# Delta-rule attention, convolution and feed-forward layer, prefill plus eight decode rows

A Trainium2 kernel in Tile, and a series of changes to it. Each change is traced through the code, then its result is given.

The kernel runs 1024 prefill columns and eight decode columns through a gated delta rule with eight heads, a convolution branch, gates and a feed-forward part. Work for a head is split into generators such as `delta_a`, `delta_b` and `decode`; the main loop spawns them and interleaves them at their `yield` lines. The tensor engine is under `manual_schedule` and keeps the traced order, while waits between engines and slots of tagged tiles are worked out by the scheduler. Many matmul results of the head work pass through `trp()`, which draws on three slots of 512 fp32 columns, one PSUM bank each. `decode` normalises a key and a query per batch row, multiplies both by the state `Sb`, forms `vn` and `od`, spreads `vn` through DRAM into `vb`, and updates `Sb`.

## The inputs

The reference program's inputs, by name, type and shape:

~~~text
x_prompt: float32 [1, 1024, 1024]
x_sample: float32 [8, 1, 1024]
state_delta: float32 [1, 8, 8, 128, 128]
state_qkv_conv: float32 [1, 8, 3, 3072]
state_conf_conv: float32 [1, 8, 30, 512]
state_ffn_conv: float32 [1, 8, 2, 5632]
norm_mix_w: float32 [1, 1024]
w_in: float32 [1, 1024, 7184]
conv_qkv_w: float32 [1, 4, 3072]
a_log: float32 [1, 8]
dt_bias: float32 [1, 8]
delta_norm_w: float32 [1, 128]
w_o_delta: float32 [1, 1024, 1024]
conf_conv_w: float32 [1, 31, 512]
conf_conv_b: float32 [1, 512]
conf_ln_w: float32 [1, 512]
conf_ln_b: float32 [1, 512]
w_o_conf: float32 [1, 512, 1024]
w_out: float32 [1, 1024, 1024]
norm_ffn_w: float32 [1, 1024]
w_up: float32 [1, 1024, 5632]
ffn_conv_w: float32 [1, 3, 5632]
ffn_conv_b: float32 [1, 5632]
w_down: float32 [1, 2816, 1024]
norm_final_w: float32 [1024]
~~~

## The kernel

This version passes the check below. Parts that the changes do not touch are left out, as marked.

~~~python
from contextlib import ExitStack
import numpy as np
import concourse.bass as bass
import concourse.tile as tile
from concourse import mybir
F32 = mybir.dt.float32
F32R = mybir.dt.float32r
I32 = mybir.dt.int32
AF = mybir.ActivationFunctionType
ALU = mybir.AluOpType
PSUM = bass.MemoryType.PSUM
DRAM = bass.MemoryType.DRAM
P = 128
D = 1024
KT = D // P
T = 1024
NB = 8
NT = T + NB
TH = 344
NTH = 3
NH = 8
NC = T // P
HB = 32
CONF = 512
CI = CONF // P
CW = 31
SC = 4
FF = 2816
NF = FF // P
FW = 3
EPS = 1e-6
Q = NT // 4
HB2 = 2 * Q
KH = KT // 2
FH = NF // 2
MAGIC = 1597463007.0
ZP = 3
QS = float(P) ** -0.5
C_ID = 0
C_TRI = 128
C_X0 = 256
C_MEAN = C_X0 + 256
C_N = C_MEAN + 128
C_MID = C_N
C_SUF = C_MID + 128
C_ALL = C_SUF + 128
IN_SHAPES = dict(
# ... lines 48 to 54 left out
OUT_SHAPES = dict(
# ... lines 56 to 58 left out
def body(tc, I, O):
    nc = tc.nc
    top = ExitStack()
    R = dict(reuse_waits="tile")
    def mul(out, a, b):
        nc.vector.tensor_tensor(out=out, in0=a, in1=b, op=ALU.mult)
    def add(out, a, b):
        nc.vector.tensor_tensor(out=out, in0=a, in1=b, op=ALU.add)
    def sub(out, a, b):
        nc.vector.tensor_tensor(out=out, in0=a, in1=b, op=ALU.subtract)
    def stt(out, a, s, b, op0, op1):
        nc.vector.scalar_tensor_tensor(out=out, in0=a, scalar=s, in1=b, op0=op0, op1=op1)
    def split(hi, lo, x):
        nc.scalar.copy(hi, x)
        sub(lo, x, hi.bitcast(F32))
    with top:
        top.enter_context(tc.manual_schedule(engines={mybir.EngineType.PE}))
        dram = top.enter_context(tc.tile_pool(name="dram", bufs=1, space=DRAM))
        cp = top.enter_context(tc.tile_pool(name="const", bufs=1, side="left", **R))
        wst, ast, mst = ExitStack(), ExitStack(), ExitStack()
        wp = wst.enter_context(tc.tile_pool(name="wp", bufs=2, side="left", **R))
        ap = ast.enter_context(tc.tile_pool(name="act", bufs=1, side="left", **R))
        mmp = mst.enter_context(tc.tile_pool(name="mmp", bufs=2, space=PSUM, **R))
        const = cp.tile([P, C_N], F32, name="const")
        ident = const[:, C_ID:C_ID + P]
        ones = cp.tile([P, P], F32, name="ones")
# ... lines 85 to 88 left out
        nrm = cp.tile([P, 3, KT], F32, name="nrm")
        th = [(t * TH, TH, TH if t < 2 else T - 2 * TH) for t in range(NTH)]
        def rsqrt(out, x, pool, shape, iters=3):
            t = pool.tile(shape, F32, tag="rs_t", name="rs_t")
            nc.vector.tensor_scalar(out=out.bitcast(I32), in0=x.bitcast(I32), scalar1=-0.5, scalar2=MAGIC,
                                    op0=ALU.mult, op1=ALU.add)
            for _ in range(iters):
                mul(t, out, out)
                stt(t, t, -0.5, x, ALU.mult, ALU.mult)
                stt(out, t, 1.5, out, ALU.add, ALU.mult)
# ... lines 99 to 114 left out
        def load_w(src, pool, htag="whi", ltag="wlo", bufs=3):
            kt = src.shape[1]
            hi = pool.tile([P, kt, P], F32R, tag=htag, name="whi", bufs=bufs)
            lo = pool.tile([P, kt, P], F32R, tag=ltag, name="wlo", bufs=bufs)
            return split_w(src, hi, lo)
        def split_w(src, hi, lo):
            kt = src.shape[1]
            for k in range(0, kt, 4):
                raw = wp.tile([P, 4, P], F32, tag="wraw", name="wraw")
                nc.sync.dma_start(raw, src[:, k:k + 4, :])
                nc.scalar.copy(hi[:, k:k + 4], raw)
                weng["e"].tensor_tensor(out=lo[:, k:k + 4], in0=raw, in1=hi[:, k:k + 4].bitcast(F32), op=ALU.subtract)
            return hi, lo
        def next_w():
            while wstate["i"] < wstate["n"] and len(wstate["ready"]) < 3:
                wstate["ready"].append(load_w(wlist[wstate["i"]], wp))
                wstate["i"] += 1
            return wstate["ready"].pop(0)
# ... lines 133 to 143 left out
        def spawn(gen, wait=1):
            job = dict(gen=gen, wait=wait, done=False)
            bg.append(job)
            return job
        def finish(job):
            while not job["done"]:
                tick()
# ... lines 151 to 164 left out
        def mmtile():
            return mmp.tile([P, TH], F32, tag="mm", name="mm")
        cst = ExitStack()
        cf = cst.enter_context(tc.tile_pool(name="conf", bufs=1, side="left", **R))
        hhi = [ap.tile([P, KT, TH], F32R, tag=f"ahi{t}", name=f"hhi{t}") for t in range(NTH)]
        hlo = [ap.tile([P, KT, TH], F32R, tag=f"alo{t}", name=f"hlo{t}") for t in range(NTH)]
        def hrhs(t):
            return (lambda k: hhi[t][:, k, :]), (lambda k: hlo[t][:, k, :])
        def col_rsqrt_g(pool, ps1, ps2, acc, w, scale, wait=4, urgent=False):
# ... lines 174 to 176 left out
            r = pool.tile([P, nj], F32, tag="nrm_r", name="nrm_r", bufs=2)
            x = pool.tile([P, nj], F32, tag="nrm_x", name="nrm_x", bufs=2)
# ... lines 179 to 195 left out
        cqw = cp.tile([P, NH, 3, SC], F32, name="cqw")
        ccw = cp.tile([P, CI, CW], F32, name="ccw")
        ccv = cp.tile([P, 3, CI], F32, name="ccv")
        dnw = cp.tile([P, 1], F32, name="dnw")
        bab = cp.tile([16, 1], F32, name="bab")
        alog = cp.tile([P, NH], F32, name="alog")
        d_gc = dram.tile([2, NH * NC, P], F32, name="d_gc")
        d_dec = dram.tile([2, NB, NH], F32, name="d_dec")
        d_og = dram.tile([NH, P, T], F32, name="d_og")
        d_c = dram.tile([CI, P, T], F32, name="d_c")
        d_ga = dram.tile([KT, P, NT], F32, name="d_ga")
        d_gb = dram.tile([KT, P, NT], F32, name="d_gb")
        d_ch = dram.tile([CI, P, NT], F32, name="d_ch")
        d_vn = dram.tile([NH, NB, P], F32, name="d_vn")
        d_x1 = dram.tile([KT, P, NT], F32, name="d_x1")
        d_y = dram.tile([NF, P, NT], F32, name="d_y")
        hs = ExitStack()
        dp = hs.enter_context(tc.tile_pool(name="dp", bufs=1, side="right", **R))
        zdec = dp.tile([P, NH, NB], F32, name="zdec")
        cdec = dp.tile([P, CI, NB], F32, name="cdec")
        bdec = dp.tile([P, NB, NH], F32, name="bdec")
        adec = dp.tile([P, NB, NH], F32, name="adec")
        od = dp.tile([P, NH, NB], F32, name="od")
        ogd = dp.tile([P, NH, NB], F32, name="ogd")
        sgp = hs.enter_context(tc.tile_pool(name="sgp", bufs=4, side="right", **R))
# ... lines 221 to 223 left out
        hp = hstk.enter_context(tc.tile_pool(name="hp", bufs=1, side="right", **R))
        pst = hs.enter_context(tc.tile_pool(name="pst", bufs=3, space=PSUM, **R))
        psc = hs.enter_context(tc.tile_pool(name="psc", bufs=1, space=PSUM, **R))
        qpo = hp.tile([P, 24, SC - 1], F32, name="qpo")
        cpo = cf.tile([P, CI, CW - 1], F32, name="cpo")
        tt = hp.tile([P, NC, P], F32, name="tt")
        nc.gpsimd.memset(tt, 0.0)
        def trp():
            return pst.tile([P, 512], F32, tag="tr", name="tr")
        def load_x(t, between={}):
# ... lines 234 to 237 left out
            xs_ = [p.tile([P, 2, TH], F32, tag=g, name="xt", bufs=b) for p, g, b in slots[t]]
# ... lines 239 to 252 left out
        def norm1(t, xk, acc, wait):
            if wait:
                yield wait
            rb = yield from col_rsqrt_g(hp, trp, trp, acc, TH, 1.0 / D, 4, True)
            last[t] = apply1(t, xk, rb, () if t == 1 else (2, 4, 6))
        w0, w1, w2 = [[wp.tile([P, KT, P], F32R, tag=g, name=g, bufs=3) for g in ("whi", "wlo")] for _ in range(3)]
        raw0 = [wp.tile([P, 4, P], F32, tag="wraw", name="wraw") for _ in range(2)]
        raw1 = cf.tile([P, KT, P], F32, tag="cacc", name="raw1")
        raw2 = hp.tile([P, KT, P], F32, tag="kT", name="raw2", bufs=2)
        acc1, acc2 = [hp.tile([P, 2, TH], F32, tag="kT", name="accs", bufs=2)[:, i, :] for i in range(2)]
        acc0 = hp.tile([P, TH], F32, tag="xs", name="acc0")
        sqt = [hp.tile([P, TH], F32, tag="raw", name="sq", bufs=2) for _ in range(2)]
        qs = [hp.tile([P, 2, TH], F32, tag="qT", name="sq", bufs=2) for _ in range(2)]
        sqt += [qs[0][:, 0, :], qs[0][:, 1, :], qs[1][:, 0, :]]
        acc1b = qs[1][:, 1, :]
        def raw_load(i):
            return lambda: nc.sync.dma_start(raw0[i], wlist[0][:, 4 * i:4 * i + 4, :])
        def sq_add(acc, x, first, eng=nc.gpsimd):
            if first:
                nc.scalar.activation(acc, x, AF.Square)
                return
            sq = sqt.pop(0)
            sqt.append(sq)
            nc.scalar.activation(sq, x, AF.Square)
            eng.tensor_tensor(out=acc, in0=acc, in1=sq, op=ALU.add)
        def split_h(w, raw, i):
            split(w[0][:, 4 * i:4 * i + 4], w[1][:, 4 * i:4 * i + 4], raw)
        with tc.manual_schedule(engines={mybir.EngineType.DVE, mybir.EngineType.Activation}):
            dmy = hp.tile([P, 1], F32, tag="fx", name="dmy")
# ... lines 282 to 311 left out
        NG = NH * NC
        bcol = hp.tile([P, NH, NC], F32, name="bcol")
        gcc = hp.tile([P, NH, NC], F32, name="gcc")
        gam = hp.tile([P, NH, NC], F32, name="gam")
        eg = hp.tile([P, NH, NC], F32, name="eg")
        gl = hp.tile([P, NH, NC], F32, name="gl")
        def tiles3(todo):
            for t in range(NTH):
                for w, ev in todo:
                    ps = mmtile()
                    gemm(ps, w, hrhs(t), KT)
                    ev(t, ps, *th[t])
        def first_tiles(evs):
            rb0 = hp.tile([P, TH], F32, tag="zs", name="rb0")
            ws = []
            nj = {}
            def norm0():
                rb = yield from col_rsqrt_g(hp, trp, trp, acc0, TH, 1.0 / D, 4, True)
                nc.scalar.copy(rb0, rb)
            def renorm0():
                yield 6
                with tc.issue_after(last[2].ins):
                    apply1(0, x0, rb0, (2, 4, 6))
# ... lines 335 to 374 left out
        def beta_alpha(bas):
            scr = hp.tile([P, T], F32, tag="vs", name="scr")
            used = dict(n=0)
            cum = hp.tile([P, 2, P], F32, tag="kt", name="cum")
            nc.sync.dma_start(cum.rearrange("p a b -> p (a b)"), I["const"][:, C_N:C_ALL])
            mid, suf = cum[:, 0], cum[:, 1]
            def carve(*sh):
                n = int(np.prod(sh))
                o, used["n"] = used["n"], used["n"] + n
                v = scr[:, o:o + n]
                return v.rearrange("p (c e) -> p c e", e=sh[-1]) if len(sh) > 1 else v
# ... lines 386 to 443 left out
        def qkv_tile(h, j, dst, sq):
            w = cqw[:, h, j, :]
            raws = []
            def ev(t, ps, t0, n, npr):
                raw = hp.tile([P, SC - 1 + TH], F32, tag="raw", name="raw", bufs=2)
# ... lines 449 to 463 left out
        def z_tile(h, dst):
            def ev(t, ps, t0, n, npr):
                nc.scalar.activation(dst[:, t0:t0 + npr], ps[:, 0:npr], AF.Silu)
                if t == 2:
                    nc.scalar.activation(zdec[:, h, :], ps[:, npr:n], AF.Silu)
            tiles3([(next_w(), ev)])
        def glu_tiles(i):
            u = cf.tile([P, CW - 1 + T], F32, tag="u", name="u")
            stc = cf.tile([P, NB, CW], F32, tag="stc", name="stc")
# ... lines 473 to 475 left out
            def ev_b(t, ps, t0, n, npr, rb=None):
                sbs[t] = cf.tile([P, TH], F32, tag="sb", name="sb")
# ... lines 478 to 497 left out
        def conf_conv(i, u, stc):
            nc.sync.dma_start(O["cs"][i], stc)
            acc = cf.tile([P, T], F32, tag="cacc", name="cacc")
# ... lines 501 to 511 left out
        CP = NT // 4
        def conf_norm():
            for q in range(4):
                t0 = q * CP
                c = cf.tile([P, CI, CP], F32, tag="u", name="c")
                scr = cf.tile([P, 3, CP], F32, tag="cacc", name="cscr")
# ... lines 518 to 540 left out
        def gate_ev(dst):
            def ev(t, ps, t0, n, npr):
                sg = sgp.tile([P, TH], F32, tag="sg", name="sg")
                nc.scalar.activation(sg, ps, AF.Tanh, scale=0.5)
                nc.scalar.dma_start(dst[:, t0:t0 + n], sg)
            return ev
        def gate(dst):
            tiles3([(next_w(), gate_ev(dst))])
        cs = [slice(c * P, (c + 1) * P) for c in range(NC)]
        def flip(src):
            ty = hp.tile([P, T], F32, tag="ty", name="ty")
            d_t = dram.tile([P, T], F32, tag="d_t", name="d_t", bufs=2)
            nc.vector.transpose(out=ty, in_=src.rearrange("p (c b r) -> p b c r", b=4, r=HB))
            nc.gpsimd.dma_start(d_t, ty)
            tv = hp.tile([P, T], F32, tag="ty", name="tv")
# ... lines 556 to 559 left out
        def turn(src):
            for half in range(2):
                g = trp()
                gv = g.rearrange("p (c i) -> p c i", i=P)
                for i in range(4):
                    nc.tensor.transpose(gv[:, i, :], src[:, cs[half * 4 + i]], ident)
                yield half, gv
        def sumsq(src, ss, h):
            if h in (0, NH - 1):
                for half, gv in turn(src):
                    for i in range(4):
                        c = half * 4 + i
                        jk = hp.tile([P, P], F32, tag="jk", name="jk")
# ... lines 573 to 577 left out
            for c in range(NC):
                jk = hp.tile([P, P], F32, tag="jk", name="jk")
                nc.scalar.activation(jk.rearrange("p (a s) -> p a s", a=4), tv[:, c], AF.Square,
                                     accum_out=ss[:, c:c + 1])
        def delta_a(X):
# ... lines 583 to 587 left out
            d_a = dram.tile([4, NC, HB, HB], F32, tag="d_a", name="d_a", bufs=2)
            d_x = dram.tile([HB, 4, NC, HB], F32, tag="d_x", name="d_x", bufs=2)
            gr = hp.tile([P, NC, P], F32, tag="gr", name="gr")
# ... lines 591 to 593 left out
            am = hp.tile([P, NC, P], F32, tag="am", name="am", bufs=2)
# ... lines 595 to 598 left out
            pt = hp.tile([P, NC, P], F32, tag="pt", name="pt", bufs=2)
# ... lines 600 to 603 left out
            ss = hp.tile([P, NC], F32, tag="ss", name="ss")
            for half in range(2):
# ... lines 606 to 610 left out
                for i in range(4):
                    c = half * 4 + i
                    jk = hp.tile([P, P], F32, tag="jk", name="jk")
# ... lines 614 to 617 left out
            rk = hp.tile([P, NC], F32, tag="rk", name="rk")
            sc = hp.tile([P, 4, NC], F32, tag="sc", name="sc", bufs=2)
# ... lines 620 to 633 left out
            ab = hp.tile([P, HB, HB], F32, tag="ab", name="ab")
# ... lines 635 to 637 left out
            xx = hp.tile([P, HB, 8], F32, tag="xx", name="xx")
            nc.gpsimd.tensor_copy(xx.rearrange("p i s -> p (i s)"), X0c)
            yield 4
            tmp = hp.tile([P, HB, 8], F32, tag="xt", name="xt")
# ... lines 642 to 648 left out
            xr = hp.tile([P, 8, HB], F32, tag="xt", name="xr")
# ... lines 650 to 652 left out
            dt = hp.tile([P, NC, HB], F32, tag="dt", name="dt")
# ... lines 654 to 658 left out
        def delta_q(X):
# ... lines 660 to 664 left out
            gr2 = hp.tile([P, NC, P], F32, tag="gr", name="gr2")
# ... lines 666 to 676 left out
            ss = hp.tile([P, NC], F32, tag="ss", name="ss")
# ... lines 678 to 681 left out
        def delta_b(X):
# ... lines 683 to 687 left out
            kt = hp.tile([P, NC, P], F32, tag="kt", name="kt")
            vs = hp.tile([P, NC, P], F32, tag="vs", name="vs")
            for src, dst, scl in ((vT, vs, brk), (kT, kt, eg[:, h, :])):
                if h in (0, NH - 1):
                    for half, gv in turn(src):
                        for i in range(4):
                            c = half * 4 + i
                            nc.scalar.activation(dst[:, c, :], gv[:, i, :], AF.Copy, scale=scl[:, c:c + 1])
                        yield
                    X["vt"] = True
# ... lines 698 to 700 left out
                for c in range(NC):
                    nc.scalar.activation(dst[:, c, :].rearrange("p (a s) -> p a s", a=4), tv[:, c], AF.Copy,
                                         scale=scl[:, c:c + 1])
                X["vt"] = True
            while "dt" not in X:
                yield
            dt, d_x = X["dt"], X["d_x"]
            for b in range(4):
                blk = slice(HB * b, HB * (b + 1))
                nc.vector.tensor_copy(tt[blk, :, blk], dt[blk])
            zp = trp()
            zv = zp[:, 0:256].rearrange("p (c i) -> p c i", i=HB)
            zs = hp.tile([P, NC, HB], F32, tag="zs", name="zs")
            xs = hp.tile([P, NC, HB], F32, tag="xs", name="xs")
            ev, odd = (slice(0, 32), slice(64, 96)), (slice(32, 64), slice(96, 128))
            nc.vector.transpose(out=xs.rearrange("p c i -> p (c i)"), in_=dt.rearrange("p c i -> p (c i)"))
            for c in range(NC):
                for e, o in zip(ev, odd):
                    nc.tensor.matmul(zv[e, c, :], am[o, c, e], dt[o, c, :], start=True, stop=True)
            with tc.high_priority():
                for e in ev:
                    nc.scalar.activation(zs[e], zv[e], AF.Copy, scale=-1.0)
            yield 2
            tp_ = trp()
            tv = tp_[:, 0:256].rearrange("p (c i) -> p c i", i=HB)
            for c in range(NC):
                for e in ev:
                    nc.tensor.matmul(tv[e, c, :], xs[e, c, :], zs[e, c, :], start=True, stop=True)
            with tc.high_priority():
                for e, o in zip(ev, odd):
                    nc.scalar.copy(tt[e, :, o], tv[e])
            yield 2
            t1p = trp()
            t1v = t1p.rearrange("p (c i) -> p c i", i=64)
            z2p = trp()
            z2v = z2p.rearrange("p (c i) -> p c i", i=64)
            for c in range(NC):
                nc.tensor.transpose(t1v[0:64, c, :], tt[0:64, c, 0:64], ident[0:64, 0:64])
            for c in range(NC):
                nc.tensor.matmul(z2v[0:64, c, :], am[64:128, c, 0:64], tt[64:128, c, 64:128], start=True, stop=True)
            t1 = hp.tile([64, NC, 64], F32, tag="zs", name="t1")
            z2 = hp.tile([64, NC, 64], F32, tag="xs", name="z2")
            with tc.high_priority():
                nc.scalar.copy(t1, t1v[0:64])
                nc.scalar.activation(z2, z2v[0:64], AF.Copy, scale=-1.0)
            yield 2
            t2p = trp()
            t2v = t2p.rearrange("p (c i) -> p c i", i=64)
            for c in range(NC):
                nc.tensor.matmul(t2v[0:64, c, :], t1[:, c, :], z2[:, c, :], start=True, stop=True)
            with tc.high_priority():
                nc.scalar.copy(tt[0:64, :, 64:128], t2v[0:64])
            X["merged"] = True
            yield 2
            while h > 0 and not Xs[h - 1].get("free"):
                yield
            S = None
            oo = hp.tile([P, NC, P], F32, tag="oo", name="oo")
            ms = hp.tile([P, NC], F32, tag="ms", name="ms", bufs=2)
            for c in range(NC):
                if c > 0:
                    pk = psc.tile([P, P], F32, tag="ch", name="pk")
                    nc.tensor.matmul(pk, kT[:, cs[c]], S, start=True, stop=True)
                    with tc.high_priority():
                        stt(vs[:, c, :], pk, nc1g[:, c:c + 1], vs[:, c, :], ALU.mult, ALU.add)
                    yield 1.5
                pv = psc.tile([P, P], F32, tag="ch", name="pv")
                nc.tensor.matmul(pv, tt[:, c, :], vs[:, c, :], start=True, stop=True)
                vn = hp.tile([P, P], F32, tag="vn", name="vn", bufs=2)
                with tc.high_priority():
                    nc.scalar.copy(vn, pv)
                po = psc.tile([P, P], F32, tag="o", name="po")
                if c > 0:
                    nc.tensor.matmul(po, qT[:, cs[c]], S, start=True, stop=False)
                yield 1
                psS = psc.tile([P, P], F32, tag="S", name="psS")
                nc.tensor.matmul(psS, kt[:, c, :], vn, start=True, stop=True)
                Sn = hp.tile([P, P], F32, tag="S", name="S", bufs=2)
                with tc.high_priority():
                    if c > 0:
                        stt(Sn, S, gl[:, h, c:c + 1], psS, ALU.mult, ALU.add)
                    else:
                        nc.vector.tensor_copy(Sn, psS)
                nc.tensor.matmul(po, pt[:, c, :], vn, start=c == 0, stop=True)
                S = Sn
                nc.scalar.activation(oo[:, c, :], po, AF.Square, accum_out=ms[:, c:c + 1])
                nc.scalar.copy(oo[:, c, :], po)
                yield 1.5 if c else 2
            nc.sync.dma_start(O["dp"][:, h, :], S)
            X.update(oo=oo, ms=ms, chained=True)
            X["fin"] = spawn(delta_c(X))
        def delta_c(X):
            h, oo, ms, rqs = X["h"], X["oo"], X["ms"], X["sc"][3]
            while h == NH - 1 and oglo[h] is None:
                yield
            f = hp.tile([P, NC], F32, tag="f", name="f", bufs=2)
            x = hp.tile([P, NC], F32, tag="fx", name="fx")
            stt(x, ms, 1.0 / P, rqs, ALU.mult, ALU.add)
            rsqrt(f, x, hp, [P, NC])
            yield 6
            while "zT" not in X:
                yield
            zT = X["zT"]
            for c in range(NC):
                nc.scalar.activation(oo[:, c, :], oo[:, c, :], AF.Copy, scale=f[:, c:c + 1])
            yield 2
            if 0 < h < NH - 1:
# ... lines 808 to 810 left out
                yield 4
                zv = zT.rearrange("p (c b r) -> p b c r", b=4, r=HB)
                for b in range(4):
                    stt(zv[:, b], tv[:, :, b], dnw, zv[:, b], ALU.mult, ALU.mult)
# ... lines 815 to 818 left out
            for qr in range(4):
                g = trp()[:, 0:256]
                gv = g.rearrange("p (c i) -> p c i", i=P)
                for i in range(2):
                    c = qr * 2 + i
                    nc.tensor.transpose(gv[:, i, :], oo[:, c, :], ident)
                og = oo[:, 2 * qr:2 * qr + 2, :].rearrange("p c i -> p (c i)")
                sl = slice(256 * qr, 256 * qr + 256)
                stt(og, g, dnw, zT[:, sl], ALU.mult, ALU.mult)
                if h == NH - 1:
# ... lines 829 to 833 left out
        def decode(h, sq_):
            nc.sync.dma_start(O["qs"][h], sq_)
            Sb = hp.tile([P, NB, P], F32, tag="Sb", name="Sb")
            nc.sync.dma_start(Sb, I["sdel"][h])
            qd = hp.tile([P, 3, NB], F32, tag="qd", name="qd")
            pr = hp.tile([P, 3, NB, SC], F32, tag="prd", name="prd")
            for j in range(3):
                mul(pr[:, j], sq_[:, j], cqw[:, h, j, :].unsqueeze(1).to_broadcast([P, NB, SC]))
            nc.vector.tensor_reduce(out=qd, in_=pr, op=ALU.add, axis=mybir.AxisListType.X)
            nc.scalar.activation(qd, qd, AF.Silu)
            kq = hp.tile([P, 2, NB], F32, tag="kq", name="kq")
            s2 = hp.tile([P, 2, NB], F32, tag="s2", name="s2")
            r = hp.tile([P, 16], F32, tag="rd", name="rd")
            nc.scalar.activation(s2, qd[:, 0:2, :], AF.Square)
            yield 8
            ps = trp()
            nc.tensor.matmul(ps[:, 0:16], ones, s2.rearrange("p a b -> p (a b)"), start=True, stop=True)
            x = hp.tile([P, 16], F32, tag="xd", name="xd")
            nc.vector.tensor_scalar(out=x, in0=ps[:, 0:16], scalar1=EPS, scalar2=None, op0=ALU.add)
            rsqrt(r, x, hp, [P, 16])
            mul(kq[:, 0], qd[:, 1, :], r[:, NB:16])
            stt(kq[:, 1], qd[:, 0, :], QS, r[:, 0:NB], ALU.mult, ALU.mult)
            dk = hp.tile([P, NB], F32, tag="dk", name="dk")
            mul(dk, kq[:, 0], kq[:, 1])
            yield 10
            ps = trp()
            nc.tensor.matmul(ps[:, 0:NB], ones, dk, start=True, stop=True)
            up = ps[:, 16:32].rearrange("p (b j) -> p b j", j=2)
            for b in range(NB):
                yield
                nc.tensor.matmul(up[:, b, :], Sb[:, b, :], kq[:, :, b], start=True, stop=True)
            vn = hp.tile([P, NB], F32, tag="vnd", name="vnd")
            t2 = hp.tile([P, NB], F32, tag="t2d", name="t2d")
            mul(vn, up[:, :, 0], adec[:, :, h])
            sub(vn, qd[:, 2, :], vn)
            mul(vn, vn, bdec[:, :, h])
            mul(t2, up[:, :, 1], adec[:, :, h])
            mul(od[:, h, :], ps[:, 0:NB], vn)
            add(od[:, h, :], od[:, h, :], t2)
            yield 4
            vp = trp()
            nc.tensor.transpose(vp[0:NB, 0:P], vn, ident)
            vr = hp.tile([NB, P], F32, tag="ol", name="vr")
            nc.scalar.copy(vr, vp[0:NB, 0:P])
            nc.sync.dma_start(d_vn[h], vr)
            vb = hp.tile([P, NB, P], F32, tag="vb", name="vb")
            nc.sync.dma_start(vb.rearrange("p h v -> p (h v)"),
                              d_vn[h].rearrange("h v -> (h v)").unsqueeze(0).broadcast_to([P, NB * P]))
            yield 14
            for b in range(NB):
                yield
                nc.scalar.activation(vb[:, b, :], vb[:, b, :], AF.Copy, scale=kq[:, 0, b:b + 1])
                stt(Sb[:, b, :], Sb[:, b, :], adec[:, b, h:h + 1], vb[:, b, :], ALU.mult, ALU.add)
            nc.sync.dma_start(O["ds"][h], Sb)
            Xs[h]["dec"] = True
        def decode_end():
            X = Xs[NH - 1]
            while not ("dec" in X and "merged" in X and "zd" in X):
                yield
            so = hp.tile([P, NH, NB], F32, tag="xx", name="so")
            nc.scalar.activation(so, od, AF.Square)
            yield 3
            ps3 = trp()
            nc.tensor.matmul(ps3[:, 0:64], ones, so.rearrange("p a b -> p (a b)"), start=True, stop=True)
            x2 = hp.tile([P, 64], F32, tag="xt", name="x2")
            r2 = hp.tile([P, NH, NB], F32, tag="dt", name="r2")
            nc.vector.tensor_scalar(out=x2, in0=ps3[:, 0:64], scalar1=1.0 / P, scalar2=EPS, op0=ALU.mult, op1=ALU.add)
            rsqrt(r2.rearrange("p a b -> p (a b)"), x2, hp, [P, 64])
            mul(od, od, r2)
            stt(ogd, od, dnw, zdec, ALU.mult, ALU.mult)
            flags["ogd"] = True
        oghi, oglo = [None] * NH, [None] * NH
        def og_split(h):
            for o in (0, 512):
                v = oglo[h][:, o:o + 512]
                nc.scalar.copy(oghi[h][:, o:o + 512], v.bitcast(F32))
                sub(v, v.bitcast(F32), oghi[h][:, o:o + 512].bitcast(F32))
        def og_load():
            slots = (("Sb", "vb"), ("kT", "am"), ("qT", "pt"), ("gr", "ab"), ("am", "vT"), ("kt", "vs"), ("tt", "kT"),
                     ("qT", "pt"))
            X, W = Xs[NH - 1], Xs[NH - 2]
            ready = (lambda: "dec" in X, lambda: "chained" in W, lambda: "chained" in W,
                     lambda: "qdone" in X and "dt" in X, lambda: "merged" in X) + (lambda: "chained" in X,) * 3
            for h in range(NH):
                while not ready[h]():
                    yield
                for i, og in enumerate((oghi, oglo)):
                    g = slots[h][i]
                    og[h] = hp.tile([P, NT], F32R, tag=g, name="og", bufs=dict(kT=2, qT=2, pt=2, am=2).get(g, 1))
# ... lines 923 to 933 left out
        def chain_b():
            for h in range(NH):
                while len(Xs) <= h:
                    yield
                yield from delta_b(Xs[h])
        def wait_x(h, key):
            while h >= 0 and key not in Xs[h]:
                tick()
        gdst = [d[m] for d in (d_ga, d_gb) for m in range(KT)]
        def z_next(h):
            wait_x(h - 1, "done")
            zT = hp.tile([P, T], F32, tag="zT", name="zT")
            z_tile(h, zT)
            Xs[h]["zT"] = zT
        conv = None
        bas = hp.tile([16, NT], F32, tag="pt", name="bas", bufs=2)
# ... lines 950 to 957 left out
        for h in range(NH):
# ... lines 959 to 970 left out
            sq_ = hp.tile([P, 3, NB, SC], F32, tag="stq", name="stq", bufs=2)
            nc.sync.dma_start(sq_, I["sqkv"][h])
            wait_x(h - 2, "chained")
            kT = hp.tile([P, T], F32, tag="kT", name="kT", bufs=2)
            qkv_tile(h, 1, kT, sq_)
            X = dict(h=h, kT=kT)
            ja = spawn(delta_a(X))
            wait_x(h - 2, "chained")
            qT = hp.tile([P, T], F32, tag="qT", name="qT", bufs=2)
# ... lines 980 to 982 left out
            vT = hp.tile([P, T], F32, tag="vT", name="vT")
# ... lines 984 to 993 left out
        def conf_tail():
            while not conv["done"]:
                yield
            yield from conf_norm()
# ... lines 998 to 1006 left out
        def mview(i, b, k, sl):
            return mt[i, b][k // 2][:, k % 2, sl]
        c0st = ExitStack()
        chi, clo = [None] * NTH, [None] * NTH
        def split_c(t):
            for k in range(CI):
                split(chi[t][k], clo[t][k], clo[t][k].bitcast(F32))
        def load_c0():
            pool = c0st.enter_context(tc.tile_pool(name="c0", bufs=1, side="left", **R))
            for v, nm in ((chi, "chi"), (clo, "clo")):
                ct = pool.tile([P, CI, TH], F32R, name=nm)
                v[0] = [ct[:, k, :] for k in range(CI)]
            nc.sync.dma_start(ct.bitcast(F32), d_ch[:, :, 0:TH].rearrange("i p t -> p i t"))
            split_c(0)
        def load_c(t):
            for v, og in ((chi, oghi), (clo, oglo)):
                v[t] = [og[k][:, 0:TH] for k in range(CI * (t - 1), CI * t)]
            for k in range(CI):
                nc.sync.dma_start(clo[t][k].bitcast(F32), d_ch[k, :, t * TH:(t + 1) * TH])
        for m in range(KT):
            w = next_w()
            for t, (t0, n, npr) in enumerate(th):
                sa = sgp.tile([P, TH], F32, tag="sg", name="sga")
# ... lines 1030 to 1039 left out
            if m == KT - 2:
# ... lines 1041 to 1043 left out
                mp1 = wst.enter_context(tc.tile_pool(name="mrg1", bufs=1, side="left", **R))
                mp0 = m0st.enter_context(tc.tile_pool(name="mrg0", bufs=1, side="left", **R))
                for i, v in ((0, "h"), (1, "l")):
                    mt[i, 1] = [mp1.tile([P, 2, HB2], F32R, tag=f"m{v}{k}", name=f"m{v}1") for k in range(KH)]
                    mt[i, 0] = [mp0.tile([P, 2, HB2], F32R, tag=f"m{v}{k}", name=f"m{v}0") for k in range(KH)]
                load_c0()
        sas = (("raw", 2), ("zs", 1), ("raw", 2), ("xs", 1))
        for m in range(KT):
            w = next_w()
            for t, (t0, n, npr) in enumerate(th):
                sg = sgp.tile([P, TH], F32, tag="sg", name="sgb")
                nc.sync.dma_start(sg, d_gb[m, :, t0:t0 + TH])
                g, bufs = sas[(NTH * m + t) % 4]
                sa = hp.tile([P, TH], F32, tag=g, name="sa", bufs=bufs)
# ... lines 1058 to 1074 left out
        tp0 = fst.enter_context(tc.tile_pool(name="tp0", bufs=1, side="right", **R))
        tmpp = fst.enter_context(tc.tile_pool(name="tmpp", bufs=1, side="right", **R))
        xp1 = nst.enter_context(tc.tile_pool(name="xp1", bufs=1, side="right", **R))
        nsp = nst.enter_context(tc.tile_pool(name="nsp", bufs=1, side="right", **R))
        xst = ExitStack()
        xp0 = xst.enter_context(tc.tile_pool(name="xp0", bufs=1, side="right", **R))
        pwst = ExitStack()
        pw = pwst.enter_context(tc.tile_pool(name="pw", bufs=3, space=PSUM, **R))
        psn2 = pst2.enter_context(tc.tile_pool(name="psn2", bufs=1, space=PSUM, **R))
        xpool = [xp0, xp1]
        ORD = (("a11", "b11"), ("s2", "t2"), ("a12", "b21"), ("s3", "t3"), ("s1", "t1"), ("a22", "t4"), ("s4", "n22"))
        mk = {}
        def slot(b, v, nm, n, w, name):
            if b == 0:
                return tp0.tile([P, n, w], F32R, tag=f"{v}_{nm}", name=name)
            i = [o for _, o in ORD].index(nm)
            if i < 3:
                return wp.tile([P, n, w], F32R, tag="whi" if v == "h" else "wlo", name=name, bufs=3)
            return mp1.tile([P, n, w], F32R, tag=f"m{v}{i - 3}", name=name)
        That, Tlot = [{}, {}], [{}, {}]
        X = [None] * 2
        nacc = {}
        def norm_ps():
            v = psn2.tile([P, 2, 512], F32, tag="nrm", name="nrm_b").rearrange("p a b -> p (a b)")
            return (lambda: v[:, 640:645]), (lambda: v)
        def sq_acc(pool, t, src, m, w):
            if m == 0:
                nacc[t] = pool.tile([P, w], F32, tag="nacc", name="nacc", bufs=1)
                nc.scalar.activation(nacc[t], src, AF.Square)
            else:
                sq = pool.tile([P, w], F32, tag="nsq", name="nsq", bufs=2)
                nc.scalar.activation(sq, src, AF.Square)
                add(nacc[t], nacc[t], sq)
        def combos(b, apply):
            x = X[b]
            def put(nm, k2, hi_src, scale, lo_fn):
                if k2 == 0:
                    That[b][nm] = slot(b, "h", nm, KH, Q, f"h_{nm}")
# ... lines 1113 to 1130 left out
            for k2 in range(2):
                apply((KH + 2 * k2, KH + 2 * k2 + 1))
                sub(q[0, 0, k2], q[0, 1, k2], q[0, 0, k2])
                t2.append(tmpp.tile([P, 2, Q], F32, tag="ttmp", name="t2", bufs=2))
# ... lines 1135 to 1156 left out
            def apply(ks):
                for k in ks:
                    stt(X[b][:, k, :], X[b][:, k, :], nrm[:, 1, k:k + 1], rb, ALU.mult, ALU.mult)
            yield from combos(b, apply)
        wo = {}
        def load_wo(i):
            if i < 2 * KT:
                wo[i] = load_w(I["wout"][i % KT], wp)
# ... lines 1165 to 1170 left out
        def raw_tile(n, name):
            rawn["i"] += 1
            if rawn["i"] % 5 < 2:
                return wp.tile([P, n, P], F32, tag="wraw", name=name)
            return up_.tile([P, n, P], F32, tag="raw", name=name, bufs=3)
        def get_raw(f):
            if f > NF:
                return
            for nm, i, h in (("a11", 1, 0), ("a21", 0, 0), ("a22", 0, 1), ("a12", 1, 1)):
                r = raw_tile(KH, "raw")
                nc.sync.dma_start(r, I["wup"][2 * (f % NF) + i][:, KH * h:KH * h + KH, :])
                raws[f, nm] = r
        def get_sum(f, nm):
            if (f, nm) not in sums:
                s_ = up_.tile([P, KH, P], F32, tag=nm, name=nm, bufs=1)
                x, y = dict(s1=("a21", "a22"), s3=("a11", "a21"), s2=("s1", "a11"), s4=("s2", "a12"))[nm]
                add(s_, (raws.get((f, x)) if x[0] == "a" else sums[f, x]), raws[f, y])
                sums[f, nm] = s_
            return sums[f, nm]
        def get_wq(f, j):
# ... lines 1191 to 1199 left out
            h = up_.tile([P, KH, P], F32R, tag="uhi", name="uhi", bufs=7)
            l = up_.tile([P, KH, P], F32R, tag="ulo", name="ulo", bufs=7)
# ... lines 1202 to 1205 left out
        for b in range(2):
            X[b] = xpool[b].tile([P, KT, HB2], F32, name=f"x{b}")
            for m in range(KT):
# ... lines 1209 to 1220 left out
                ps = pw.tile([P, 2, 512], F32, tag="mm", name="mm")
# ... lines 1222 to 1229 left out
                if b == 1 and m == KT - 5:
                    finish(n2j[0])
                    xst.close()
                    up_ = ust.enter_context(tc.tile_pool(name="upw", bufs=1, side="left", **R))
# ... lines 1234 to 1251 left out
        def small(f):
            return [pt_.tile([P, 2, Q], F32, tag=g, name=g, bufs=1) for g in ("p1s", "u2", "u3")]
        alt = dict(i=0, pool=None)
        def ptile():
            alt["i"] += 1
            if alt["pool"] is not None and alt["i"] % 4 == 0:
                return alt["pool"].tile([P, 2, 512], F32, tag="mm", name="mm")
            return pw.tile([P, 2, 512], F32, tag="mm", name="mm")
        fp_ = None
        def views(raw):
            return raw[:, FW - 1:FW - 1 + NT].rearrange("p (b h c) -> p b h c", b=2, h=2)
        class Tile_:
            pass
        def begin(f):
            u = Tile_()
            u.f, u.x, u.y, u.z, u.o = f, ptile(), ptile(), ptile(), 0
            u.p1s, u.u2, u.u3 = small(f)
            return u
        def outs(u):
            u.rg = fp_.tile([P, FW - 1 + NT], F32, tag="rg", name="rg")
            u.rv = fp_.tile([P, FW - 1 + NT], F32, tag="rv", name="rv")
            nc.gpsimd.memset(u.rg[:, 0:FW - 1], 0.0)
            nc.gpsimd.memset(u.rv[:, 0:FW - 1], 0.0)
            u.vg, u.vv = views(u.rg), views(u.rv)
        halo = {}
        def outs_half(u, b):
            for i, v, w in ((0, "rg", "vg"), (1, "rv", "vv")):
                r = tmpp.tile([P, FW - 1 + HB2], F32, tag=f"{v}h", name=v)
                if b == 0:
                    nc.gpsimd.memset(r[:, 0:FW - 1], 0.0)
                    halo[i] = tmpp.tile([P, FW - 1], F32, tag=f"halo{i}", name="halo")
# ... lines 1283 to 1287 left out
        def e_p1(u, so, s):
            nc.scalar.copy(u.p1s[:, s, :], u.x[:, s, 0:Q])
        def e_u2(u, so, s):
            sub(u.u2[:, s, :], u.y[:, s, 0:Q], u.p1s[:, s, :])
        def e_c11(u, so, s):
            nc.scalar.copy(u.vv[:, so, 0, :], u.x[:, s, 0:Q])
        def e_u3(u, so, s):
            sub(u.u3[:, s, :], u.y[:, s, 0:Q], u.p1s[:, s, :])
        def e_c22(u, so, s):
            add(u.vg[:, so, 1, :], u.z[:, s, 0:Q], u.u3[:, s, :])
        def e_c21(u, so, s):
            sub(u.vg[:, so, 0, :], u.y[:, s, 0:Q], u.p1s[:, s, :])
        def e_c12(u, so, s):
            stt(u.vv[:, so, 1, :], u.z[:, s, 0:Q], -1.0, u.u2[:, s, :], ALU.mult, ALU.subtract)
        EV = (e_p1, e_u2, e_c11, e_u3, e_c22, e_c21, e_c12)
        DST = ("x", "y", "x", "y", "z", "y", "z")
        FIRST = (True, True, False, False, True, False, False)
        LAST = (False, False, True, False, False, True, True)
        def stage(u, j, bs, ev=True):
            prod(u.f, j, getattr(u, DST[j]), bs, FIRST[j], LAST[j])
            if ev:
                with tc.high_priority():
                    EV[j](u, slice(u.o + bs[0], u.o + bs[-1] + 1), slice(bs[0], bs[-1] + 1))
# ... lines 1311 to 1319 left out
        def activate(u, t0=0, t1=T):
            f, n = u.f % NF, t1 - t0
            ag = fp_.tile([P, NT], F32, tag="ag", name="ag")[:, 0:n]
            av = fp_.tile([P, NT], F32, tag="av", name="av", bufs=2)[:, 0:n]
# ... lines 1324 to 1345 left out
        alt["pool"] = pwst.enter_context(tc.tile_pool(name="pw2", bufs=1, space=PSUM, **R))
        alt["i"] = 3
        fp_ = fst.enter_context(tc.tile_pool(name="ffn", bufs=1, side="right", **R))
        stf = fp_.tile([P, 2 * NF, NB, FW], F32, name="stf")
        cfw = fp_.tile([P, 2 * NF, FW], F32, name="cfw")
        cfb = fp_.tile([P, 2 * NF], F32, name="cfb")
        fpo = fp_.tile([P, 2 * NF, FW - 1], F32, name="fpo")
# ... lines 1353 to 1377 left out
        LAG = 3
# ... lines 1379 to 1386 left out
        def load_d():
# ... lines 1388 to 1393 left out
            wh = up_.tile([P, n, P], F32R, tag="uhi", name="wdh", bufs=7)
            wl = up_.tile([P, n, P], F32R, tag="ulo", name="wdl", bufs=7)
# ... lines 1396 to 1415 left out
        def decode():
            nc.sync.dma_start(O["fp"], fpo)
            nc.sync.dma_start(O["fs"], stf)
            pr = fp_.tile([P, 2 * NF, NB, FW], F32, tag="rg", name="fpr")
            mul(pr, stf, cfw.unsqueeze(2).to_broadcast([P, 2 * NF, NB, FW]))
            dacc = fp_.tile([P, 2 * NF, NB], F32, tag="ag", name="dacc")
            nc.vector.tensor_reduce(out=dacc, in_=pr, op=ALU.add, axis=mybir.AxisListType.X)
            add(dacc, dacc, cfb.unsqueeze(2).to_broadcast([P, 2 * NF, NB]))
            dv = dacc.rearrange("p (f g) b -> p f g b", g=2)
            yd = fp_.tile([P, NF, NB], F32, tag="rv", name="yd")
            nc.scalar.activation(yd, dv[:, :, 0, :], AF.Silu)
            mul(yd, yd, dv[:, :, 1, :])
            nc.sync.dma_start(d_y[:, :, T:NT].rearrange("f p b -> p f b"), yd)
        pwst.close()
        mm2 = fst.enter_context(tc.tile_pool(name="mm2", bufs=6, space=PSUM, **R))
        psn3 = fst.enter_context(tc.tile_pool(name="psn3", bufs=1, space=PSUM, **R))
        XN = (("av", 2), ("av", 2), ("ag", 1), ("rv", 1), ("rg", 1))
        xn = {}
        def xn_(t, m):
            i = 3 * t + m // 3
            if (t, m // 3) not in xn:
                tag, bufs = XN[i % 5]
                xn[t, m // 3] = fp_.tile([P, 3, TH], F32, tag=tag, name="xn", bufs=bufs)
            return xn[t, m // 3][:, m % 3, :]
        def sq_acc2(t, src, m):
            if m == 0:
                nacc[t] = tmpp.tile([P, TH], F32, tag="p1s", name="nacc", bufs=1)
                nc.scalar.activation(nacc[t], src, AF.Square)
            else:
                sq = tmpp.tile([P, TH], F32, tag=("u2", "u3")[m % 2], name="nsq", bufs=1)
                nc.scalar.activation(sq, src, AF.Square)
                add(nacc[t], nacc[t], sq)
        def final(t):
            t0, n, _ = th[t]
            yield 1
            v = psn3.tile([P, 2, 512], F32, tag="nrm", name="nrm_b")
# ... lines 1452 to 1458 left out
        for i, (t, m, h) in enumerate(seq):
            t0 = t * TH
            if h == 0:
                chain[t, m] = mm2.tile([P, TH], F32, tag="mm", name="mm")
            if h == 1:
                xs = tmpp.tile([P, TH], F32, tag="ttmp", name="xs", bufs=2)
# ... lines 1465 to 1517 left out
    def tiles(w):
        k, m = w.shape
        return np.ascontiguousarray(w.reshape(k // P, P, m // P, P).transpose(2, 1, 0, 3))
    def chan(v):
        return np.moveaxis(v.reshape(v.shape[:-1] + (-1, P)), -1, 0)
# ... lines 1523 to 1526 left out
    def pair(v):
        return v.reshape(v.shape[:-1] + (2, NF, P)).swapaxes(-3, -2).reshape(v.shape)
    def pad(v):
        return np.concatenate([v, np.zeros(v.shape[:-1] + (1,), np.float32)], -1)
# ... lines 1531 to 1553 left out
    def rows(v):
        return np.moveaxis(v, 0, -1)
    def unpair(v):
        return v.reshape(v.shape[:-1] + (NF, 2, P)).swapaxes(-3, -2).reshape(v.shape)
    def pstate(v):
        x = v.transpose(2, 1, 0)
        return x.reshape(1, 1, x.shape[0], -1)
    def sstate(v):
        x = v[:, :, :, 1:].transpose(2, 3, 1, 0)
        return x.reshape(1, x.shape[0], x.shape[1], -1)
# ... lines 1564 to 1574 left out
def kernel(**inputs):
# ... lines 1576 to 1579 left out
    ins = {k: nc.dram_tensor("in_" + k, a.shape, F32, kind="ExternalInput").ap() for k, a in arrays.items()}
    outs = {k: nc.dram_tensor("out_" + k, s, F32, kind="ExternalOutput").ap() for k, s in OUT_SHAPES.items()}
# ... lines 1582 to 1586 left out
~~~

## The check

Each version is built for the chip and then run in the instruction-level simulator with its race detector on. The run must end, and the outputs must be finite and agree with the reference within bounds. A version can fail by a data race (a PSUM bank conflict among them), a semaphore race, a deadlock, NaN or inf, wrong values, a read of memory that it has not written, or a refusal by the build. The simulator fills memory that was never written with NaN and refuses most reads of bytes that still belong to an earlier tile. Tile gives a tile its slot at its first write; tiles of one tag take their slots in the order in which the code first writes them, while other ready work may be reordered; a deadlock over slots is found when the kernel is built.

## Change 1, to the kernel above

~~~diff
--- before.py
+++ after.py
@@ -731,25 +731,31 @@
                     nc.scalar.copy(tt[e, :, o], tv[e])
             yield 2
             t1p = trp()
-            t1v = t1p.rearrange("p (c i) -> p c i", i=64)
+            t1v = t1p[:, 0:256].rearrange("p (c i) -> p c i", i=64)
             z2p = trp()
-            z2v = z2p.rearrange("p (c i) -> p c i", i=64)
+            z2v = z2p[:, 0:256].rearrange("p (c i) -> p c i", i=64)
+            lh = slice(0, 64), slice(64, 128)
             for c in range(NC):
-                nc.tensor.transpose(t1v[0:64, c, :], tt[0:64, c, 0:64], ident[0:64, 0:64])
+                nc.tensor.matmul(t1v[lh[c % 2], c // 2, :], tt[0:64, c, 0:64], ident[0:64, 0:64], start=True, stop=True,
+                                 skip_group_check=True)
             for c in range(NC):
-                nc.tensor.matmul(z2v[0:64, c, :], am[64:128, c, 0:64], tt[64:128, c, 64:128], start=True, stop=True)
-            t1 = hp.tile([64, NC, 64], F32, tag="zs", name="t1")
-            z2 = hp.tile([64, NC, 64], F32, tag="xs", name="z2")
+                nc.tensor.matmul(z2v[lh[c % 2], c // 2, :], am[64:128, c, 0:64], tt[64:128, c, 64:128], start=True,
+                                 stop=True, skip_group_check=True)
+            t1 = hp.tile([P, NC // 2, 64], F32, tag="zs", name="t1")
+            z2 = hp.tile([P, NC // 2, 64], F32, tag="xs", name="z2")
             with tc.high_priority():
-                nc.scalar.copy(t1, t1v[0:64])
-                nc.scalar.activation(z2, z2v[0:64], AF.Copy, scale=-1.0)
+                nc.scalar.copy(t1, t1v)
+                nc.scalar.activation(z2, z2v, AF.Copy, scale=-1.0)
             yield 2
             t2p = trp()
-            t2v = t2p.rearrange("p (c i) -> p c i", i=64)
+            t2v = t2p[:, 0:256].rearrange("p (c i) -> p c i", i=64)
             for c in range(NC):
-                nc.tensor.matmul(t2v[0:64, c, :], t1[:, c, :], z2[:, c, :], start=True, stop=True)
+                nc.tensor.matmul(t2v[lh[c % 2], c // 2, :], t1[lh[c % 2], c // 2, :], z2[lh[c % 2], c // 2, :], start=True,
+                                 stop=True, skip_group_check=True)
+            tv2 = tt[0:64, :, 64:128].rearrange("p (c a) i -> p a c i", a=2)
             with tc.high_priority():
-                nc.scalar.copy(tt[0:64, :, 64:128], t2v[0:64])
+                nc.scalar.copy(tv2[:, 0], t2v[lh[0]])
+                nc.vector.tensor_copy(tv2[:, 1], t2v[lh[1]])
             X["merged"] = True
             yield 2
             while h > 0 and not Xs[h - 1].get("free"):
~~~

The 64-wide block merge in `delta_b` now spreads its eight chunks over both partition halves of `t1p`, `z2p` and `t2p`, with plain matmuls replacing the transposes and two copies filling `tt`. Two things are to be checked: whether each chunk `c` keeps matching halves and columns from `t1v` and `z2v` through to `tv2`, and whether `start=True` matmuls sharing one bank leave every earlier result intact.

Chunk `c` enters `t1v` at `[lh[c % 2], c // 2, :]`: even chunks in partitions 0 to 63, odd ones in 64 to 127, with four 64-column blocks. `z2v` uses the same index, the copies to `t1` and `z2` keep it, and each `t2v` matmul reads both operands there and writes there. A matmul gives `lhsT.T @ rhs`, so `tt` against `ident` is the transpose. `tv2` splits the chunk axis as `(c a)` with `a=2`, so `tv2[:, 0]` takes chunks 0, 2, 4, 6 from `t2v[lh[0]]`, and `tv2[:, 1]` the odd ones. Every chunk keeps its place.

Eight 64 by 64 results fill 128 partitions of 256 columns, each complete with `start=True`. The Trainium skill, "PSUM — Partial Sum Buffer", states that such a start clears status bits, not data, and that different row tiles must not write one bank and quadrant together. `t1p` is written from rows 0 to 63 only, `z2p` from rows 64 to 127 only, and in `t2p` each row half owns one partition half. Earlier results stay intact.

Verdict: it passes the check.

Result: the version passed the check.

## Change 2, to the kernel above

~~~diff
--- before.py
+++ after.py
@@ -868,7 +868,7 @@
             sub(vn, qd[:, 2, :], vn)
             mul(vn, vn, bdec[:, :, h])
             mul(t2, up[:, :, 1], adec[:, :, h])
-            mul(od[:, h, :], ps[:, 0:NB], vn)
+            mul(od[:, h, :], dk, vn)
             add(od[:, h, :], od[:, h, :], t2)
             yield 4
             vp = trp()
~~~

In `decode`, the product written to `od[:, h, :]` takes its first factor from the SBUF tile `dk` instead of the PSUM columns `ps[:, 0:NB]`. Two things are to be checked: whether `dk` holds, on every partition, the key-query dot product that `od` needs, and whether `up`, in the same tile as the now unread `ps[:, 0:NB]`, still holds valid values when `vn` and `t2` read it.

`mul(dk, kq[:, 0], kq[:, 1])` multiplies lane by lane. On partition `p` and batch row `b`, `dk` holds the normalised key element `p` times the scaled query element `p`, one of 128 terms. The sum over partitions is made only by `nc.tensor.matmul(ps[:, 0:NB], ones, dk, start=True, stop=True)`, which puts the whole dot product on every partition of `ps[:, 0:NB]`. In `od[:, h, :]` the partition is a value index, so each one needs the full sum. With `dk` as the factor, partition `p` multiplies `vn` by its own single term, and the other 127 are lost.

`up` views columns 16 to 31 of the same `ps`. Each of its eight matmuls writes two columns with `start=True`, which clears status bits and no data, so `vn` and `t2` still read correct values.

The wrong product is added to the correct `t2`. `decode_end` then squares `od`, scales it by `r2` and writes it into `ogd`, so for all eight heads the decode rows carry wrong values onward.

Verdict: it gives wrong values.

Result: the version gave wrong values.

~~~text
output 0 (1, 1024, 1024): relative error 3.537e-06 (under 2e-2 is asked for); farthest at (0, 1015, 214): 41.02553939819336 for 41.02730941772461
output 1 (8, 1, 1024): relative error 7.620e-01 (under 2e-2 is asked for); farthest at (4, 0, 395): -49.06785583496094 for 98.4141616821289
output 2 (1, 1, 8, 128, 128): relative error 6.904e-06 (under 2e-2 is asked for); farthest at (0, 0, 4, 125, 29): 2.6690311431884766 for 2.6690943241119385
output 3 (1, 1, 3, 3072): relative error 3.241e-07 (under 2e-2 is asked for); farthest at (0, 0, 0, 1346): -3.744964361190796 for -3.7449707984924316
output 4 (1, 1, 30, 512): relative error 4.064e-07 (under 2e-2 is asked for); farthest at (0, 0, 16, 280): 8.653730392456055 for 8.65372371673584
[cut]
~~~

## Change 3, to the kernel above

~~~diff
--- before.py
+++ after.py
@@ -833,6 +833,8 @@
             X["free"] = X["done"] = True
         def decode(h, sq_):
             nc.sync.dma_start(O["qs"][h], sq_)
+            while h > 0 and "dec" not in Xs[h - 1]:
+                yield
             Sb = hp.tile([P, NB, P], F32, tag="Sb", name="Sb")
             nc.sync.dma_start(Sb, I["sdel"][h])
             qd = hp.tile([P, 3, NB], F32, tag="qd", name="qd")
@@ -841,34 +843,47 @@
                 mul(pr[:, j], sq_[:, j], cqw[:, h, j, :].unsqueeze(1).to_broadcast([P, NB, SC]))
             nc.vector.tensor_reduce(out=qd, in_=pr, op=ALU.add, axis=mybir.AxisListType.X)
             nc.scalar.activation(qd, qd, AF.Silu)
+            s2 = hp.tile([P, 3, NB], F32, tag="s2", name="s2")
+            r = hp.tile([P, 16], F32, tag="rd", name="rd")
+            nc.scalar.activation(s2[:, 0:2], qd[:, 0:2, :], AF.Square)
+            mul(s2[:, 2], qd[:, 0, :], qd[:, 1, :])
+            yield 8
+            kw = hp.tile([P, 4, P], F32, tag="vb", name="kw")
+            kqz = kw[:, 0:2].rearrange("p a (b j) -> p (a b) j", j=HB)
+            nc.gpsimd.memset(kw[:, 0:2], 0.0)
             kq = hp.tile([P, 2, NB], F32, tag="kq", name="kq")
-            s2 = hp.tile([P, 2, NB], F32, tag="s2", name="s2")
-            r = hp.tile([P, 16], F32, tag="rd", name="rd")
-            nc.scalar.activation(s2, qd[:, 0:2, :], AF.Square)
-            yield 8
             ps = trp()
-            nc.tensor.matmul(ps[:, 0:16], ones, s2.rearrange("p a b -> p (a b)"), start=True, stop=True)
+            nc.tensor.matmul(ps[:, 0:24], ones, s2.rearrange("p a b -> p (a b)"), start=True, stop=True)
             x = hp.tile([P, 16], F32, tag="xd", name="xd")
             nc.vector.tensor_scalar(out=x, in0=ps[:, 0:16], scalar1=EPS, scalar2=None, op0=ALU.add)
             rsqrt(r, x, hp, [P, 16])
             mul(kq[:, 0], qd[:, 1, :], r[:, NB:16])
             stt(kq[:, 1], qd[:, 0, :], QS, r[:, 0:NB], ALU.mult, ALU.mult)
             dk = hp.tile([P, NB], F32, tag="dk", name="dk")
-            mul(dk, kq[:, 0], kq[:, 1])
+            mul(dk, r[:, NB:16], r[:, 0:NB])
+            stt(dk, ps[:, 16:24], QS, dk, ALU.mult, ALU.mult)
+            nc.gpsimd.tensor_copy(kqz[:, :, 0:2], kq.rearrange("p j b -> p b j"))
             yield 10
             ps = trp()
-            nc.tensor.matmul(ps[:, 0:NB], ones, dk, start=True, stop=True)
-            up = ps[:, 16:32].rearrange("p (b j) -> p b j", j=2)
+            uv = ps[:, 0:2 * P].rearrange("p (a v) -> p a v", v=P)
             for b in range(NB):
-                yield
-                nc.tensor.matmul(up[:, b, :], Sb[:, b, :], kq[:, :, b], start=True, stop=True)
+                g = slice(HB * (b % 4), HB * (b % 4) + HB)
+                nc.tensor.matmul(uv[g, b // 4, :], kqz[:, b, :], Sb[:, b, :], start=True, stop=True,
+                                 skip_group_check=True)
+            us = kw[:, 2:4]
+            nc.scalar.copy(us, uv)
+            yield 4
+            ps = trp()
+            for a in range(2):
+                nc.tensor.matmul(ps[:, 8 * a:8 * a + 8], us[:, a, :], ident.rearrange("p (g x) -> p g x", x=HB)[:, :, 0:2], start=True, stop=True)
+            up = ps[:, 0:16].rearrange("p (b j) -> p b j", j=2)
             vn = hp.tile([P, NB], F32, tag="vnd", name="vnd")
             t2 = hp.tile([P, NB], F32, tag="t2d", name="t2d")
             mul(vn, up[:, :, 0], adec[:, :, h])
             sub(vn, qd[:, 2, :], vn)
             mul(vn, vn, bdec[:, :, h])
             mul(t2, up[:, :, 1], adec[:, :, h])
-            mul(od[:, h, :], ps[:, 0:NB], vn)
+            mul(od[:, h, :], dk, vn)
             add(od[:, h, :], od[:, h, :], t2)
             yield 4
             vp = trp()
~~~

`decode` now waits for the previous head, makes `Sb` the moving operand with zero-padded keys and queries in `kqz`, turns the result back through `us`, and computes `dk` from summed products. Two things are to be checked: whether `kw` and `vb`, sharing one slot, are written and last read in a compatible order across heads, and whether `up[:, b, j]` receives the row that `uv` stored for it.

`kw` of a head is touched by the memset, the copy into `kqz`, eight `uv` matmuls, the copy to `us` and two matmuls that read `us`. All of them feed `vn`, and `vb` is first written by the DMA of `d_vn[h]`, which comes from `vn`. The later `scale=kq[:, 0, b:b + 1]` reads the separate tile `kq`. So `kw` is released without `vb`. The last read of `vb` precedes `Xs[h]["dec"] = True`, and the next head passes its `while` only after that. The one slot goes to `kw`, `vb`, then the next `kw`, each waiting on earlier work alone.

Block `b` of `kqz` is 32 columns: key, query and 30 zeros. Its matmul writes rows `32 * (b % 4)` onward of `uv[:, b // 4, :]`, so all 256 columns are written on 128 partitions. The identity columns `32 * g + x` pick row `32 * g + x` of block `a` into column `8a + 2g + x`. With `b = 4a + g` this is `2b + x`, which is `up[:, b, x]`. `dk` is the summed product times both inverse norms and `QS`.

Verdict: it passes the check.

Result: the version passed the check.

## Change 4, on top of change 3

~~~diff
--- before.py
+++ after.py
@@ -883,7 +883,7 @@
             sub(vn, qd[:, 2, :], vn)
             mul(vn, vn, bdec[:, :, h])
             mul(t2, up[:, :, 1], adec[:, :, h])
-            mul(od[:, h, :], dk, vn)
+            mul(od[:, h, :], ps[:, 0:NB], vn)
             add(od[:, h, :], od[:, h, :], t2)
             yield 4
             vp = trp()
~~~

In the reworked `decode`, the product written to `od[:, h, :]` takes its first factor from `ps[:, 0:NB]` instead of `dk`. Two things are to be checked: whether the `ps` tile in force at that line holds the scaled key-query dot products in columns `0:NB`, and whether those columns are disjoint from the ones that `up` views for `vn` and `t2`.

`ps` is assigned by `trp()` three times before the line. The first tile holds the 24 sums, among them the key-query sums in columns 16 to 23, which `stt(dk, ps[:, 16:24], QS, dk, ALU.mult, ALU.mult)` reads. The second is viewed as `uv`. The third is filled by the two matmuls into `ps[:, 8 * a:8 * a + 8]` and is the one in force. No matmul sums into it a product of key and query; the scaled dot product exists only in `dk`. So `ps[:, 0:NB]` does not hold it.

`up` is `ps[:, 0:16]` split as `(b j)` with `j=2`, so column `n` is `up[:, n // 2, n % 2]`. Columns 0 to 7 are therefore the key and query rows of batch rows 0 to 3, and they lie entirely inside `up`. `vn` and `t2` still read their own columns correctly.

For batch row 5, `od` multiplies `vn` by `up[:, 2, 1]`, the query result of batch row 2 against its state. Each row gets some key or query result as its factor, and `decode_end` carries it through `ogd` into the decode rows.

Verdict: it gives wrong values.

Result: the version gave wrong values.

~~~text
output 0 (1, 1024, 1024): relative error 3.537e-06 (under 2e-2 is asked for); farthest at (0, 1015, 214): 41.02553939819336 for 41.02730941772461
output 1 (8, 1, 1024): relative error 1.010e+00 (under 2e-2 is asked for); farthest at (4, 0, 812): -60.423030853271484 for 84.49083709716797
output 2 (1, 1, 8, 128, 128): relative error 6.904e-06 (under 2e-2 is asked for); farthest at (0, 0, 4, 125, 29): 2.6690311431884766 for 2.6690943241119385
output 3 (1, 1, 3, 3072): relative error 3.241e-07 (under 2e-2 is asked for); farthest at (0, 0, 0, 1346): -3.744964361190796 for -3.7449707984924316
output 4 (1, 1, 30, 512): relative error 4.064e-07 (under 2e-2 is asked for); farthest at (0, 0, 16, 280): 8.653730392456055 for 8.65372371673584
[cut]
~~~

## Change 5, on top of change 1

~~~diff
--- before.py
+++ after.py
@@ -732,8 +732,7 @@
             yield 2
             t1p = trp()
             t1v = t1p[:, 0:256].rearrange("p (c i) -> p c i", i=64)
-            z2p = trp()
-            z2v = z2p[:, 0:256].rearrange("p (c i) -> p c i", i=64)
+            z2v = t1p[:, 256:512].rearrange("p (c i) -> p c i", i=64)
             lh = slice(0, 64), slice(64, 128)
             for c in range(NC):
                 nc.tensor.matmul(t1v[lh[c % 2], c // 2, :], tt[0:64, c, 0:64], ident[0:64, 0:64], start=True, stop=True,
~~~

The merge in `delta_b` drops the separate tile `z2p` and places `z2v` in columns 256 to 511 of `t1p`, beside `t1v`. Two things are to be checked: whether the `start=True` matmuls into `z2v` leave the finished data of `t1v` in that bank intact, and whether the copies to `t1` and `z2` are kept apart from tensor-engine writes to the shared bank.

Each matmul into `t1v` or `z2v` is a complete result with `start=True, stop=True`. A start clears status bits of the bank and leaves data, and nothing accumulates afterwards, so the flags do no harm to `t1v`.

The copies to `t1` and `z2` run on the scalar engine and are traced after both loops. Tile serializes any same-bank pair of two engines within one tile, so they wait for those matmuls and are kept apart from the writes.

What decides is one loop against the other. The first takes its stationary operand from `tt[0:64, c, 0:64]`, rows 0 to 63; the second from `am[64:128, c, 0:64]`, rows 64 to 127. At `c` = 6 the first writes partitions 0 to 63, columns 192 to 255; at `c` = 0 the second writes partitions 0 to 63, columns 256 to 319, of the same bank. No reader of `t1p` stands between them, so only issue order does. The Trainium skill, "PSUM — Partial Sum Buffer", says different row tiles may not access one bank together and that software must synchronise them. These two writes race.

Verdict: it fails with a data race.

Result: the version failed with a data race.

~~~text
PsumBankConflict: PSUM bank conflict (core 0): PE WRITE(tr_2179) and the earlier PE WRITE(tr_2179) both use PSUM bank 2, partitions 0-31, and nothing orders them: the earlier instruction is PE instruction #994 and engine PE is only synchronized with PE instructions through #971. PSUM collision: two Tensor Engine matmuls from different row tiles (stationary operands at SBUF partitions 0 and 64, tiling mode 64x64) write the same PSUM bank quadrant (partitions 0-63 and 0-63) without ordering. The PE array runs different row tiles of one tiling mode concurrently; on trn2 this is NRT error 1004 (PSUM_COLLISION) at 4 or more fp32 columns per matmul and silently wrong sums at 1-2 columns. Order the two with a semaphore wait, or put them on different banks. (neuron-cc's scheduler fences such pairs, in a pass concourse does not run; Tile serializes the accesses to each PSUM bank.)
[cut]
~~~

## Change 6, on top of change 3

~~~diff
--- before.py
+++ after.py
@@ -851,7 +851,7 @@
             kw = hp.tile([P, 4, P], F32, tag="vb", name="kw")
             kqz = kw[:, 0:2].rearrange("p a (b j) -> p (a b) j", j=HB)
             nc.gpsimd.memset(kw[:, 0:2], 0.0)
-            kq = hp.tile([P, 2, NB], F32, tag="kq", name="kq")
+            kq = kqz.rearrange("p b j -> p j b")
             ps = trp()
             nc.tensor.matmul(ps[:, 0:24], ones, s2.rearrange("p a b -> p (a b)"), start=True, stop=True)
             x = hp.tile([P, 16], F32, tag="xd", name="xd")
@@ -862,7 +862,6 @@
             dk = hp.tile([P, NB], F32, tag="dk", name="dk")
             mul(dk, r[:, NB:16], r[:, 0:NB])
             stt(dk, ps[:, 16:24], QS, dk, ALU.mult, ALU.mult)
-            nc.gpsimd.tensor_copy(kqz[:, :, 0:2], kq.rearrange("p j b -> p b j"))
             yield 10
             ps = trp()
             uv = ps[:, 0:2 * P].rearrange("p (a v) -> p a v", v=P)
~~~

`kq` stops being a tile of its own and becomes a rearranged view of `kqz` inside `kw`, so the copy into `kqz` is removed. Two things are to be checked: whether every read of `kq` comes before `vb` needs the slot that `kw` holds under the same tag, and whether the writes to `kq[:, 0]` and `kq[:, 1]` land in columns 0 and 1 of each `kqz` block after the memset.

`kq` is now part of `kw`, which takes the only slot of tag `vb` (pool `hp`, `bufs=1`) at its memset. The last reads of `kq` are the eight activations with `scale=kq[:, 0, b:b + 1]`, and they work on `vb[:, b, :]`. `vb` is first written before them, by the DMA from `d_vn[h]`. So `kq` is still needed when `vb` asks for the slot.

`kqz` is `[P, 8, 32]`, and `"p b j -> p j b"` makes `kq[:, 0]` column 0 of every block and `kq[:, 1]` column 1. Both are written after the memset on the same bytes, and the other 30 columns stay zero. This place holds.

The circle closes in head 0, where `while h > 0` does not wait. The DMA into `vb` needs one slot and none is free, because `kw` holds it. `kw` is released when its last accessor, the activation for `b` = 7, is done. That activation needs `vb[:, 7, :]`, which the DMA has not filled. One slot, two tiles alive together: the build finds a deadlock.

Verdict: it deadlocks.

Result: the version deadlocked.

~~~text
DeadlockException: Deadlock detected!
Tile nrm_x_11069 (needed by I-11070, InstMemset from kernel.py::179) is waiting for a slot of tag 'nrm_x' (without tag= or offset=, a tile's tag is its name) of pool 'conf' (bufs=2); all of that tag's slots are held by nrm_x_10132, nrm_x_10602.
Tile Sb_2225 (needed by I-2226, InstDMACopy from kernel.py::839) is waiting for a slot of tag 'Sb' (without tag= or offset=, a tile's tag is its name) of pool 'hp' (bufs=1); all of that tag's slots are held by Sb_1181.
Tile u_4697 (needed by I-4700, InstMemset from kernel.py::474) is waiting for a slot of tag 'u' (without tag= or offset=, a tile's tag is its name) of pool 'conf' (bufs=1); all of that tag's slots are held by u_2386.
[cut]
~~~
